# A change to a kernel

A Trainium2 kernel in Tile. Each change is traced through the code before it is run; then its result is given, and at the end why.

## The inputs

From the reference program:

~~~python
D_MODEL = 2048
BATCH = 1
SEQ = 1024
DEPTH = 1
DEC_BATCH = 8
DEC_SEQ = 8
PAST_LEN = 4096
PAGE_SIZE = 128
D_MIX = D_MODEL
HEAD_DIM_A = 64
D_A = (3 * D_MIX) // 8
H_A = D_A // HEAD_DIM_A
D_B = D_MIX // 4
G_B = 4
C_B = D_B // G_B
CHUNK_B = 128
D_C = D_MIX - D_A - D_B
DH_C = 128
H_C = D_C // DH_C
CHUNK_C = 128
CONV_W = 4
PATTERNS = ((128, 1), (512, 4), (2048, 16))
WIN_MAX = 2048
BLK_A = 128
N_BUCKETS = 32
MAX_DIST = 2048
EPS = 1e-6
_SIZES = (D_A, D_A, D_A, D_A, D_B, D_B, D_B, 2 * D_C, D_C, D_C, D_C, H_C, H_C)
D_IN = sum(_SIZES)
SPLIT_IDX = tuple(int(s) for s in np.cumsum(_SIZES)[:-1])
kernel_name = 'hybrid_dilated_gmlp_mlstm_decoder_step'
_first_inputs = setup_inputs
_narrow_inputs = setup_inputs
~~~

The reference program's inputs, by name, type and shape:

~~~text
x_prompt: float32 [1, 1024, 2048]
x_sample: float32 [8, 8, 2048]
c_prompt: float32 [1, 2048]
c_sample: float32 [8, 2048]
cache_k_win: float32 [1, 8, 2048, 12, 64]
cache_v_win: float32 [1, 8, 2048, 12, 64]
state_conv: float32 [1, 8, 3, 1536]
state_C: float32 [1, 8, 6, 128, 128]
state_n: float32 [1, 8, 6, 128]
state_m: float32 [1, 8, 6]
rel_bias: float32 [32, 12]
norm_g: float32 [1, 2048]
ada_w: float32 [1, 2048, 6144]
ada_b: float32 [1, 6144]
w_in: float32 [1, 2048, 8460]
qn_g: float32 [1, 64]
kn_g: float32 [1, 64]
sgu_g: float32 [1, 512]
sgu_w: float32 [1, 4, 128, 128]
sgu_b: float32 [1, 4, 128]
conv_w: float32 [1, 4, 1536]
conv_b: float32 [1, 1536]
f_bias: float32 [1, 6]
i_bias: float32 [1, 6]
hn_g: float32 [1, 768]
w_out: float32 [1, 2048, 2048]
~~~

## The kernel

This version passes the check below. Parts that the changes do not touch are left out, as marked.

~~~python
import math
from collections import deque
from contextlib import ExitStack
import numpy as np
import concourse.bass as bass
import concourse.tile as tile
from concourse import mybir
FT = mybir.dt.float32
FR = mybir.dt.float32r
I32 = mybir.dt.int32
AF = mybir.ActivationFunctionType
OP = mybir.AluOpType
AX = mybir.AxisListType
D = 2048
NPR = 1024
NB = 8
NT = 8
NSM = NB * NT
TOK = NPR + NSM
CH = ((0, 384), (384, 384), (768, 320))
BLK = ((0, 128, 256), (0, 128, 256), (0, 128, 192))
KT = 16
HA, HC, GB = 12, 6, 4
EPS = 1e-6
NEG = -1.0e30
LB = 1376
CSC = 128 ** -0.5
def _tiles():
    t = [("vb", g) for g in range(GB)]
    t += [("va", 0), ("va", 1), ("va", 4), ("va", 5)]
    for h in range(HC):
        t += [("vc", h), ("oc", h), ("zc", h), ("qc", h), ("kc", h)]
    t += [("va", 2), ("va", 3), ("ka", 0), ("ka", 1), ("qa", 0), ("qa", 1)]
    for g in range(GB):
        t += [("ub", g), ("zb", g)]
    t += [("ka", 2), ("ka", 3), ("qa", 2), ("qa", 3)]
    t += [("ka", 4), ("ka", 5), ("qa", 4), ("qa", 5)]
    t += [("za", p) for p in range(6)]
    return t
TILES = _tiles()
_OFF = {}
# ... lines 42 to 46 left out
_FIELDS = (
# ... lines 48 to 51 left out
FO = {}
# ... lines 53 to 56 left out
NCST = _o
class Weights:
    def __init__(self, nc, pool, jobs):
        self.nc, self.pool, self.jobs = nc, pool, jobs
        self.raw, self.parts = {}, {}
        self.nd = self.ns = self.n = 0
    def dma_to(self, j):
        while self.nd <= min(j, len(self.jobs) - 1):
            src, nk = self.jobs[self.nd]
            t = self.pool.tile([128, 512], FT, tag="wraw", name="wraw", bufs=4)
            d = t[:, :nk * 128]
            self.nc.sync.dma_start(d.rearrange("p (j c) -> p j c", j=2) if len(src.shape) == 3 else d, src)
            self.raw[self.nd] = t
            self.nd += 1
    def split_to(self, j):
        while self.ns <= min(j, len(self.jobs) - 1):
            self.dma_to(self.ns)
            n = self.jobs[self.ns][1] * 128
            raw = self.raw.pop(self.ns)
            wh = self.pool.tile([128, 512], FR, tag="wh", name="wh", bufs=4)
            wl = self.pool.tile([128, 512], FR, tag="wl", name="wl", bufs=4)
            self.nc.scalar.copy(wh[:, :n], raw[:, :n])
            self.nc.gpsimd.tensor_tensor(wl[:, :n], raw[:, :n], wh[:, :n].bitcast(FT), op=OP.subtract)
            self.parts[self.ns] = (wh, wl)
            self.ns += 1
    def get(self, ahead=True):
        j = self.n
        self.n += 1
        if ahead:
            self.split_to(j + 2)
            self.dma_to(j + 5)
        return self.parts.pop(j)
def body(tc, I, O):
    nc = tc.nc
    V, S, T, G, SP = nc.vector, nc.scalar, nc.tensor, nc.gpsimd, nc.sync
    stack = ExitStack()
    PS = bass.MemoryType.PSUM
    def pool(name, st=None, **kw):
        return (st or stack).enter_context(tc.tile_pool(name=name, **kw))
    cp = pool("consts", bufs=1)
# ... lines 97 to 101 left out
    bgs = ExitStack()
    bgp = pool("bgp", bgs, bufs=1, space=PS)
    def slot(name, dt=FT):
        return up.tile([128, TOK], dt, tag="s", name=name)
    def et(name="e"):
        return ev.tile([128, 388], FT, tag="e", name=name, bufs=7)
    def bank(name="bg"):
        return bgp.tile([128, 512], FT, tag="bg", name=name, bufs=4)
# ... lines 110 to 117 left out
    def dap(t, off, ap):
        return bass.AP(tensor=t.tensor, offset=t.offset + off, ap=ap)
    hp, lp, stores = deque(), deque(), deque()
    state = {"acc": 0.0, "rate": 1.0}
    def later(f, n=3):
        stores.append([n, f])
    def step(q):
        while q:
            try:
                next(q[0])
                return True
            except StopIteration:
                q.popleft()
        return False
    def age():
        for s in stores:
            s[0] -= 1
        while stores and stores[0][0] <= 0:
            stores.popleft()[1]()
    def drain(q):
        while step(q):
            age()
    def tick():
        age()
        step(hp)
        state["acc"] += state["rate"]
        while state["acc"] >= 1.0:
            state["acc"] -= 1.0
            step(lp)
    def weave(*gens):
        gens = deque(gens)
        while gens:
            g = gens.popleft()
            try:
                next(g)
                gens.append(g)
                yield
            except StopIteration:
                pass
    def flush():
        while stores:
            stores.popleft()[1]()
    cst = cp.tile([128, NCST], FT, name="cst")
    SP.dma_start(cst, I["cst"])
    def C(name, a=None, b=None, rows=128, r0=0):
        o, w = FO[name]
        a = 0 if a is None else a
        b = w if b is None else b
        return cst[r0:r0 + rows, o + a:o + b]
    ident = C("ident")
    def rsqrt(out, a, p, shape, tag):
        t = ev.tile([128, 32], FT, tag="rs", name="rs", bufs=2)
        n = int(np.prod(shape[1:]))
        t = t[:p, :n]
        if len(shape) == 3:
            t = t.rearrange("p (a b) -> p a b", a=shape[1])
        V.tensor_scalar(out.bitcast(I32), a.bitcast(I32), -0.5, 1597463007.0, op0=OP.mult, op1=OP.add)
        for _ in range(3):
            V.tensor_tensor(t, out, out, op=OP.mult)
            V.scalar_tensor_tensor(t, t, -0.5, a, op0=OP.mult, op1=OP.mult)
            V.scalar_tensor_tensor(out, t, 1.5, out, op0=OP.add, op1=OP.mult)
    NST = 4
    win, wout = I["win"], I["wout"]
    def wsrc(t, i, k0, nk):
        return t[i, :, k0 * 128:(k0 + nk) * 128]
    jobs = []
# ... lines 184 to 189 left out
    KA = list(range(10, 16)) + list(range(6, 10))
    KB = list(range(6))
    for dm in range(KT):
        jobs += [(wsrc(wout, dm, k0, nk), nk) for k0, nk in ((10, 4), (14, 2), (6, 4))]
    for dm in range(KT):
        jobs += [(wsrc(wout, dm, k0, nk), nk) for k0, nk in ((0, 4), (4, 2))]
    W = Weights(nc, wp, jobs)
    def products(ps, n, wh, wl, rows, t0, first, last):
        for i, (rh, rl) in enumerate(rows):
            a = slice(i * 128, (i + 1) * 128)
            T.matmul(ps[:, :n], wh[:, a], rh[:, t0:t0 + n], start=first and i == 0, stop=False)
            T.matmul(ps[:, :n], wh[:, a], rl[:, t0:t0 + n], start=False, stop=False)
            T.matmul(ps[:, :n], wl[:, a], rh[:, t0:t0 + n], start=False, stop=last and i == len(rows) - 1)
    ND9 = 9
    gate = cp.tile([128, KT, ND9], FT, name="gate")
    sel = cp.tile([96, 128], FR, name="sel")
    knew = cp.tile([128, 2, 2, NSM], FT, name="knew")
    qg8 = cp.tile([128, 1], FT, name="qg8")
    V.tensor_scalar(qg8, C("qg"), 0.125, None, op0=OP.mult)
    t = et("sel")
    SP.dma_start(t[:96, :128], I["sel"][:96])
    V.tensor_copy(sel, t[:96, :128])
    st0 = ExitStack()
    s0 = pool("start", st0, bufs=1)
    def big(name, p=128):
        return s0.tile([p, TOK], FT, tag="big", name=name, bufs=5)
    def token_sums(ps, sq, first, last):
        for c, (t0, n) in enumerate(CH):
            T.matmul(ps[32 * c:32 * c + 32, :n], C("ones").to_broadcast([128, 32]), sq[:, t0:t0 + n], start=first,
                     stop=last, skip_group_check=True)
    def token_rsqrt(ps, n, out, wait):
        t = et("ts")
        S.copy(t[0:64, :384], ps[0:64, :384])
        S.copy(t[64:96, :320], ps[64:96, :320])
        yield
        ps = bank("tr")
# ... lines 226 to 228 left out
        T.transpose(ps[:, 256:288], t[64:96, 192:320], ident[64:96, 64:96])
        ss, rs = et("ss")[:, 0:9], et("rs9")[:, 0:9]
        V.tensor_scalar(ss.rearrange("p (c j) -> p j c", c=3), ps[:, :288].rearrange("p (j c x) -> p j c x", j=3, c=3)[:, :, :, 0],
                        1.0 / n, EPS, op0=OP.mult, op1=OP.add)
# ... lines 233 to 235 left out
        for c, (t0, n) in enumerate(CH):
# ... lines 237 to 241 left out
    csp = s0.tile([128, KT, 32], FT, name="csp")
# ... lines 243 to 247 left out
    V.tensor_scalar(c9, c9, 0.5, None, op0=OP.mult)
    V.scalar_tensor_tensor(c9, ctt, 1.0, c9, op0=OP.add, op1=OP.mult)
# ... lines 250 to 256 left out
    def ada_dma(n):
        while ada_n[0] < min(n, 12 * 8):
            g, i = divmod(ada_n[0], 8)
            if g == 0:
                h, i = divmod(i, 4)
                t = s0.tile([128, 4, 256], FT, tag="ad", name="ad", bufs=4)
                SP.dma_start(t, I["adaw"][0].rearrange("p (k c) -> p k c", k=KT)[:, 4 * i:4 * i + 4, 256 * h:256 * h + 256])
            else:
                t = s0.tile([128, 2, 512], FT, tag="ad", name="ad", bufs=4)
                SP.dma_start(t, I["adaw"][g, :, 1024 * i:1024 * i + 1024].rearrange("p (k c) -> p k c", k=2))
            adr.append(t)
            ada_n[0] += 1
    used = [0]
    def ada_set(ps, s_):
        ada_dma(used[0] + 4)
        for i in range(2):
            t = adr.popleft()
            for r in range(2):
                j = 2 * i + r
                T.matmul(ps[32 * j:32 * j + 32, :], csp[:, 4 * s_ + j, :], t[:, r, :], start=(s_ == 0), stop=(s_ == 3),
                         skip_group_check=True)
        used[0] += 2
    def ada_half(k):
        ps = bank("ad")
# ... lines 281 to 293 left out
    def ada_sum(ps, n=2):
        t = [et("at")[:, :256] for _ in range(n)]
        for i in range(n):
            S.copy(t[i], ps[:, 256 * i:256 * i + 256])
        return t
    def ada_turn(t):
        ps = bank("at")
        n = 2 * len(t)
        for r in range(n):
            T.transpose(ps[:, 128 * r:128 * r + 128], t[r // 2][:, 128 * (r % 2):128 * (r % 2) + 128], ident)
        s = ev.tile([128, 4, ND9], FT, tag="ads", name="ads", bufs=2)
        V.tensor_reduce(s[:, :n], ps[:, :128 * n].rearrange("p (r q x) -> p r x q", r=n, q=4)[:, :, 0:ND9, :], axis=AX.X,
                        op=OP.add)
        return s
# ... lines 308 to 310 left out
    ps = bank("st")
# ... lines 312 to 318 left out
    rbc = s0.tile([128, TOK], FT, tag="big", name="rbc", bufs=5)
# ... lines 320 to 322 left out
    def scaled(k, eng):
        eng.tensor_tensor(xs[k], xs[k], rbc, op=OP.mult)
    def modulation(k, nk, ads):
        md = ev.tile([128, 2, 2, ND9], FT, tag="md", name="md", bufs=2)
        a4 = ads.rearrange("p (k s) r -> p k s r", k=2)[:, :nk]
        def row(name, k0):
            return C(name, k0, k0 + nk)[:, :, None].to_broadcast([128, nk, ND9])
        m = md[:, :nk]
        V.tensor_tensor(m[:, :, 0, :], a4[:, :, 0, :], row("adab", k), op=OP.add)
        V.tensor_tensor(m[:, :, 1, :], a4[:, :, 1, :], row("adab", KT + k), op=OP.add)
        V.scalar_tensor_tensor(m[:, :, 1, :], m[:, :, 1, :], 1.0, row("ng", k), op0=OP.add, op1=OP.mult)
        return [md[:, i] for i in range(nk)]
    def modulate(k, md, t0=0, t1=TOK):
        x = xs[k]
        if t0 == 0:
            hH.append(slot("hH", FR))
        a = slice(t0, min(t1, NPR))
        V.tensor_scalar(x[:, a], x[:, a], md[:, 1, 0:1], md[:, 0, 0:1], op0=OP.mult, op1=OP.add)
        if t1 == TOK:
            x3 = x[:, NPR:].rearrange("p (b t) -> p b t", b=NB)
            V.tensor_tensor(x3, x3, md[:, 1, 1:9][:, :, None].to_broadcast([128, NB, NT]), op=OP.mult)
            V.tensor_tensor(x3, x3, md[:, 0, 1:9][:, :, None].to_broadcast([128, NB, NT]), op=OP.add)
        S.copy(hH[k][:, t0:t1], x[:, t0:t1])
    def modulate_low(k, t0=0, t1=TOK, eng=V):
        if t0 == 0:
            hL.append(slot("hL", FR))
        eng.tensor_tensor(hL[k][:, t0:t1], xs[k][:, t0:t1], hH[k][:, t0:t1].bitcast(FT), op=OP.subtract)
    def ada_group(g):
        ps = bank("ad")
# ... lines 352 to 391 left out
    def big(name, p=128):
        return s0.tile([p, TOK], FT, tag="big", name=name, bufs=5)
    ifw = []
    def gate_weights():
        raw = s0.tile([128, 1024], FT, tag="ad", name="ifr", bufs=4)
        SP.dma_start(raw[:, :512], I["wif"])
        w = s0.tile([128, KT, 2, 32], FR, tag="ad", name="ifw", bufs=4)
        r3 = raw[:, :512].rearrange("p (k c) -> p k c", k=KT)
        S.copy(w[:, :, 0, :], r3)
        V.tensor_tensor(w[:, :, 1, :], r3, w[:, :, 0, :].bitcast(FT), op=OP.subtract)
        ifw.append(w)
# ... lines 403 to 422 left out
    def high(ks, c):
        t0, n = CH[c]
        for k in ks:
            modulate(k, md01[k], t0, t0 + n)
    def low(ks, c):
        t0, n = CH[c]
        for k in ks:
            modulate_low(k, t0, t0 + n, G if k else V)
# ... lines 431 to 433 left out
    for k in range(2):
        for c, (t0, n) in enumerate(CH):
            for j in range(NST):
                ps = mm.tile([128, 512], FT, tag="mm", name="mm")
# ... lines 438 to 462 left out
    AT = [{0: (1,), 3: (1,), 5: (1,), 6: (1,), 7: (1, 2), 8: (1,), 10: (2,)} for _ in range(8)]
    AT[1] = {0: (1,), 2: (1,), 3: (1,), 5: (1,), 6: (1,), 7: (1,), 8: (1,), 9: (1, 2), 11: (2,)}
    AT[6] = {0: (1,), 2: (1,), 4: (1,), 5: (1,), 7: (1,), 8: (1,)}
    for g in range(1, 8):
        u = 0
        for jj in range(2):
            wh, wl = W.get()
            for jt in range(2):
                j = 2 * jj + jt
                a = slice(256 * jt, 256 * jt + 256)
                for c, (t0, n) in enumerate(CH):
                    ps = mm.tile([128, 512], FT, tag="mm", name="mm")
# ... lines 475 to 487 left out
    def ada_gates():
        for g in range(8, 12):
            yield from ada_group(g)
    def column(j, handler, during=None):
        ps = [None] * 3
        for q in range(4):
            wh, wl = W.get()
            for c, (t0, n) in enumerate(CH):
                if q == 0:
                    ps[c] = mm.tile([128, 512], FT, tag="mm", name="mm")
                products(ps[c], n, wh, wl, [(hH[k], hL[k]) for k in range(4 * q, 4 * q + 4)], t0, q == 0, q == 3)
                if q == 3:
                    handler(c, ps[c], t0, n)
                tick()
            if during is not None:
                during(q)
    col = {x: i for i, x in enumerate(TILES)}
    nat = cp.tile([128, 9, 4, HC], FT, name="nat")
    wcb = cp.tile([128, HC, 16], FT, name="wcb")
    s_m = cp.tile([HC, NB], FT, name="smt")
    p_m = cp.tile([HC, 1], FT, name="pmt")
    ift = []
    def gate_column():
        ift.append(big("ift"))
        R, w = ift[0], ifw[0]
        for c, (t0, n) in enumerate(CH):
            ps = mm.tile([128, 512], FT, tag="mm", name="mm")
            for k in range(KT):
                T.matmul(ps[0:64, :n], w[:, k].rearrange("p s c -> p (s c)"), hH[k][:, t0:t0 + n], start=(k == 0),
                         stop=False, skip_group_check=True)
                T.matmul(ps[0:32, :n], w[:, k, 0, :], hL[k][:, t0:t0 + n], start=False, stop=(k == KT - 1),
                         skip_group_check=True)
            S.copy(R[0:64, t0:t0 + n], ps[0:64, :n])
    def gates_prep():
        R = ift[0]
        for c, (t0, n) in enumerate(CH):
# ... lines 524 to 529 left out
        m9 = s0.tile([HC, 3, NB, 9], FT, name="m9")
        mp = s0.tile([HC, 3, 16], FT, name="mp")
# ... lines 532 to 535 left out
        V.tensor_scalar(t2, t2, 1.0, None, op0=OP.add)
        S.activation(t2, t2, AF.Ln)
        yield
        V.scalar_tensor_tensor(lf, lf, 0.0, t2, op0=OP.min, op1=OP.subtract)
# ... lines 540 to 542 left out
        V.tensor_tensor_scan(bh, t2, lf, 0.0, op0=OP.mult, op1=OP.add)
# ... lines 544 to 559 left out
        V.tensor_tensor(ng, bh, mt, op=OP.subtract)
# ... lines 561 to 571 left out
            def v3(x):
                return x[:, view].rearrange("p (c t) -> p c t", t=k)
# ... lines 574 to 589 left out
        ps = bank("nt")
# ... lines 591 to 595 left out
    def h_va(p):
        def nat_v(c, t, n):
            yield
            ps = bank("vn")
            for j in range((n + 127) // 128):
                w = min(128, n - 128 * j)
                T.transpose(ps[:w, 128 * j:128 * j + 128], t[:, 128 * j:128 * j + w], ident)
            o = et("vo")
            yield
            full = n // 128
            S.copy(o[:, :128 * full], ps[:, :128 * full])
            r0 = CH[c][0]
            later(lambda: SP.dma_start(
                O["p_v"][r0:r0 + 128 * full, 128 * p:128 * p + 128].rearrange("(j t) d -> t j d", t=128),
                o[:, :128 * full].rearrange("t (j d) -> t j d", d=128)))
            if n % 128:
                S.copy(o[:NSM, 128 * full:128 * full + 128], ps[:NSM, 128 * full:128 * full + 128])
                later(lambda: SP.dma_start(O["s_v"][:, 128 * p:128 * p + 128], o[:NSM, 128 * full:128 * full + 128]))
            yield
        def f(c, ps, t0, n):
            while len(hp) > 1:
                step(hp)
            t = et("va")
            S.copy(t[:, :n], ps[:, :n])
            hp.append(nat_v(c, t, n))
        return f
    gate_column()
    lp.append(weave(gates_prep(), ada_gates()))
    state["rate"] = 1.0
    for p in (0, 1, 4, 5):
        column(col["va", p], h_va(p))
    drain(lp)
    flush()
    st0.close()
    def rms(cc, g, emit):
        yield
        ps = bank("rq")
        for c, (t0, n) in enumerate(CH):
            T.matmul(ps[32 * c:32 * c + 32, :n], C("half"), cc[c][1][:, :n], start=True, stop=True, skip_group_check=True)
        a = cc[0][1]
        V.tensor_scalar(a[0:64, :384], ps[0:64, :384], 1.0 / 64, EPS, op0=OP.mult, op1=OP.add)
        V.tensor_scalar(a[64:96, :320], ps[64:96, :320], 1.0 / 64, EPS, op0=OP.mult, op1=OP.add)
        V.memset(a[64:96, 320:384], 1.0)
        y, t = et("y")[:96, :384], et("t")[:96, :384]
        a = a[:96, :384]
        V.tensor_scalar(y.bitcast(I32), a.bitcast(I32), -0.5, 1597463007.0, op0=OP.mult, op1=OP.add)
        for i in range(3):
            if i < 2:
                yield
            V.tensor_tensor(t, y, y, op=OP.mult)
            V.scalar_tensor_tensor(t, t, -0.5, a, op0=OP.mult, op1=OP.mult)
            V.scalar_tensor_tensor(y, t, 1.5, y, op0=OP.add, op1=OP.mult)
        yh, yc = (ev.tile([128, 388], FR, tag="e", name=x, bufs=7)[:96, :384] for x in ("yh", "yc"))
        yield
        S.copy(yh, y)
        yield
        V.scalar_tensor_tensor(yc, y, C("low", rows=96), yh.bitcast(FT), op0=OP.mult, op1=OP.subtract)
        yield
        for c, (t0, n) in enumerate(CH):
            raw = cc[c][0]
            ps = bank("rb")
            r = slice(32 * c, 32 * c + 32)
            T.matmul(ps[:, :n], sel[r, :], yc[r, :n], start=True, stop=True)
            V.scalar_tensor_tensor(raw[:, :n], raw[:, :n], g, ps[:, :n], op0=OP.mult, op1=OP.mult)
            emit(c, raw, t0, n)
            yield
    qst_ = []
    def h_qka(p, isk):
        qd, i = divmod(p, 2)
        def emit(c, t, t0, n):
            npr = n if c < 2 else n - NSM
            dst = O["p_k"][128 * p:128 * p + 128, t0:t0 + npr] if isk else qD[p, :, t0:t0 + npr]
            later(lambda: SP.dma_start(dst, t[:, :npr]), 2)
            if c < 2:
                return
            if isk:
                V.tensor_copy(knew[:, qd % 2, i, :], t[:, npr:n])
                later(lambda: SP.dma_start(O["s_k"][128 * p:128 * p + 128, :], t[:, npr:n]), 2)
                return
            for h in range(2):
                a = slice(64 * h, 64 * h + 64)
                o = 16 * i + 8 * h
                V.tensor_copy(qst_[0][a, qd % 2, i, :, o:o + 8], t[a, npr:n].rearrange("p (b t) -> p b t", b=NB))
        cc = []
        def f(c, ps, t0, n):
            if c == 0:
                drain(hp)
            raw, sq = et("raw"), et("sq")
            S.copy(raw[:, :n], ps[:, :n])
            S.activation(sq[:, :n], ps[:, :n], AF.Square)
            cc.append((raw, sq))
            if c == 2:
                hp.append(rms(cc, C("kg") if isk else qg8, emit))
        return f
    st1 = ExitStack()
    mp_ = pool("mlstm", st1, bufs=1)
    cw = mp_.tile([128, 12, 4], FT, name="cw")
    cb = mp_.tile([128, 12], FT, name="cb")
    V.tensor_scalar(cw, C("convw").rearrange("p (a b) -> p a b", a=12), 0.5, None, op0=OP.mult)
    V.tensor_scalar(cb, C("convb"), 0.5, None, op0=OP.mult)
    hg4 = mp_.tile([128, HC], FT, name="hg4")
    V.tensor_scalar(hg4, C("hng"), 0.25, None, op0=OP.mult)
    sconv = mp_.tile([128, 12, NB, 3], FT, name="sconv")
    SP.dma_start(sconv, I["sconv"])
    pcv = mp_.tile([128, 12, 3], FT, name="pcv")
    scv = mp_.tile([128, 12, NB, 3], FT, name="scv")
    pnt = mp_.tile([128, HC], FT, name="pnt")
    snt = mp_.tile([128, HC, NB], FT, name="snt")
    mt_ = {}
    def mtile(name, bufs):
        return mp_.tile([128, TOK], FT, tag=name, name=name, bufs=bufs)
    def h_v(h):
        def f(c, ps, t0, n):
            if c == 0:
                mt_["v", h] = mtile("vT", 2)
            S.copy(mt_["v", h][:, t0:t0 + n], ps[:, :n])
        return f
    def h_o(h):
        def f(c, ps, t0, n):
            if c == 0:
                mt_["g", h] = mtile("gT", 2)
            g = mt_["g", h][:, t0:t0 + n]
            S.activation(g, ps[:, :n], AF.Tanh, scale=0.5)
            G.tensor_scalar(g, g, 1.0, None, op0=OP.add)
        return f
    def h_z(h):
        def f(c, ps, t0, n):
            g = mt_["g", h][:, t0:t0 + n]
            t = et("tz")
            S.activation(t[:, :n], ps[:, :n], AF.Tanh, scale=0.5)
            V.scalar_tensor_tensor(t[:, :n], t[:, :n], 1.0, ps[:, :n], op0=OP.add, op1=OP.mult)
            G.tensor_tensor(g, g, t[:, :n], op=OP.mult)
        return f
    def h_qk(h, isk):
        m = h + HC * isk
        keep = {}
        def f(c, ps, t0, n):
# ... lines 733 to 736 left out
            R = et("R")
# ... lines 738 to 743 left out
            if c == 2:
                Rs = ev.tile([128, NB, 11], FT, tag="Rs", name="Rs", bufs=1)
                S.copy(Rs[:, :, 3:], ps[:, npr:n].rearrange("p (b t) -> p b t", b=NB))
            u, t = et("u"), et("t")
            S.activation(u[:, :npr], R[:, 0:npr], AF.Identity, scale=cw[:, m, 0:1], bias=cb[:, m:m + 1])
            for j in range(1, 4):
                V.scalar_tensor_tensor(u[:, :npr], R[:, j:j + npr], cw[:, m, j:j + 1], u[:, :npr],
                                       op0=OP.mult, op1=OP.add)
            if c == 2:
                V.tensor_copy(pcv[:, m, :], R[:, npr:npr + 3])
                V.tensor_copy(Rs[:, :, 0:3], sconv[:, m])
                us = u[:, npr:n].rearrange("p (b t) -> p b t", b=NB)
                V.tensor_scalar(us, Rs[:, :, 0:NT], cw[:, m, 0:1], cb[:, m:m + 1], op0=OP.mult, op1=OP.add)
                for j in range(1, 4):
                    V.scalar_tensor_tensor(us, Rs[:, :, j:j + NT], cw[:, m, j:j + 1], us, op0=OP.mult, op1=OP.add)
                V.tensor_copy(scv[:, m], Rs[:, :, 8:11])
            S.activation(t[:, :n], u[:, :n], AF.Tanh)
            V.scalar_tensor_tensor(dst[:, t0:t0 + n], t[:, :n], 1.0, u[:, :n], op0=OP.add, op1=OP.mult)
        return f
    def small(name, shape, bufs=2):
        return mp_.tile(shape, FT, tag=name, name=name, bufs=bufs)
    def mlstm(h):
# ... lines 766 to 771 left out
        for i in range(2):
            c0.append(mp_.tile([128, 4, 129], FT, tag="c0", name="c0", bufs=2))
# ... lines 774 to 786 left out
        def first(c, p):
            a = slice(128 * c, 128 * c + p)
            b1 = bank("b1")
            T.matmul(b1[:p, 0:p], kT[:, a], qT[:, a], start=True, stop=True)
            T.transpose(b1[:p, 128:256], kT[:, a], ident)
            T.transpose(b1[:p, 256:384], vT[:, a], ident)
            return b1
        def second(c, p, b1):
            E = small("E", [128, 128])
            kw = small("kw", [128, 128])
            vn = small("vn", [128, 129])
            a = slice(128 * c, 128 * c + p)
            S.activation(E[:p, :p], ngm[:p, a], AF.Exp, bias=nat[:p, c, 0, h:h + 1])
            V.memset(vn[:p, 128:129], 1.0)
            V.tensor_copy(vn[:p, :128], b1[:p, 256:384])
            S.activation(kw[:p], b1[:p, 128:256], AF.Copy, scale=nat[:p, c, 1, h:h + 1])
            V.scalar_tensor_tensor(E[:p, :p], b1[:p, 0:p], CSC, E[:p, :p], op0=OP.mult, op1=OP.mult)
            return E, kw, vn
        def collect(nd, c, p, b3, tmp):
            if tmp is None:
                V.tensor_copy(nd, b3[:p, 0:128])
                V.tensor_copy(den[:p, c:c + 1], b3[:p, 128:129])
            else:
                V.tensor_tensor(nd, b3[:p, 0:128], tmp[:p, 0:128], op=OP.add)
                V.tensor_tensor(den[:p, c:c + 1], b3[:p, 128:129], tmp[:p, 128:129], op=OP.add)
            S.activation(b3[:p, 0:128], nd, AF.Square, accum_out=ssq[:p, c:c + 1])
# ... lines 813 to 842 left out
        V.tensor_copy(pnt[:, h:h + 1], cn[:, 128:129])
        later(lambda: SP.dma_start(O["p_C"][h], cn[:, 0:128]))
        p = NSM
        b1 = first(8, p)
        b2 = bank("b2")
        for j in range(4):
            for i in range(2):
                T.matmul(b2[32 * i:32 * i + 32, 0:129], qm[:, 160 * i + 32 * j:160 * i + 32 * j + 32], c0[i][:, j, :],
                         start=(j == 0), stop=(j == 3), skip_group_check=True)
        A, kw, vn = second(8, p, b1)
        tmp = small("tmp", [128, 129])
        S.activation(tmp[:p], b2[:p, 0:129], AF.Copy, scale=nat[:p, 8, 2, h:h + 1])
        kv = ev.tile([128, 388], FR, tag="e", name="kvp", bufs=7)
        kwh, vns, kwl = kv[:, 0:128], kv[:, 128:256], kv[:p, 256:384]
        S.copy(kwh[:p], kw[:p])
        S.copy(kwh[p:], kw[:p])
        S.copy(vns[:p], vn[:p, :128])
        yield
        b3 = bank("b3")
        T.matmul(b3[:p, 0:129], A[:p, :p], vn[:p], start=True, stop=True)
        T.matmul(b3[:, 256:264], kw[:p], C("bm01", rows=p), start=True, stop=True)
        V.tensor_tensor(kwl, kw[:p], kwh[:p].bitcast(FT), op=OP.subtract)
        V.tensor_tensor(vns[p:], vn[:p, :128], vns[:p].bitcast(FT), op=OP.subtract)
        collect(nds, 8, p, b3, tmp)
        wcs = wcb[:, h, 8:16]
        V.tensor_tensor(snt[:, h], C("n0", 8 * h, 8 * h + 8), wcs, op=OP.mult)
        V.tensor_tensor(snt[:, h], snt[:, h], b3[:, 256:264], op=OP.add)
        for i in range(2):
            c = c0[i][:, :, 0:128]
            G.tensor_tensor(c, c, wcs[:, 4 * i:4 * i + 4][:, :, None].to_broadcast([128, 4, 128]), op=OP.mult)
            vm = mp_.tile([128, 4, 128], FR, tag="vm", name="vm", bufs=1)
            V.tensor_tensor(vm, vns.bitcast(FT)[:, None, :].to_broadcast([128, 4, 128]),
                            C("bm01", 4 * i, 4 * i + 4)[:, :, None].to_broadcast([128, 4, 128]), op=OP.mult)
            yield
            yield
            b3 = bank("b3")
            v2 = vm.rearrange("p b v -> p (b v)")
            T.matmul(b3, kwh, v2, start=True, stop=False)
            T.matmul(b3, kwl, v2[:p], start=False, stop=True)
            V.tensor_tensor(c, c, b3.rearrange("p (b v) -> p b v", b=4), op=OP.add)
            later(lambda i=i: SP.dma_start(
                O["s_C"][h, :, 4 * i * 128:(4 * i + 4) * 128].rearrange("k (b v) -> k b v", b=4), c0[i][:, :, 0:128]))
        yield
        em = nat[:, :, 3, h]
        sc = small("sc", [128, 9])
        r2 = et("r2")[:, :9]
        V.scalar_tensor_tensor(sc, den, -1.0, den, op0=OP.mult, op1=OP.max)
        V.tensor_tensor(sc, sc, em, op=OP.max)
        V.reciprocal(sc, sc)
        V.tensor_tensor(r2, sc, sc, op=OP.mult)
        V.tensor_tensor(r2, r2, ssq, op=OP.mult)
        V.tensor_scalar(r2, r2, 1.0 / 128, EPS, op0=OP.mult, op1=OP.add)
        rsqrt(den, r2, 128, (128, 9), "m")
        V.tensor_tensor(sc, sc, den, op=OP.mult)
# ... lines 897 to 913 left out
        V.scalar_tensor_tensor(gT[:, NPR:], b1[:, 0:NSM], hg4[:, h:h + 1], gT[:, NPR:], op0=OP.mult, op1=OP.mult)
        later(lambda: SP.dma_start(yD[10 + h], gT))
        yield
    state["rate"] = 1.15
# ... lines 918 to 923 left out
        column(col["kc", h], h_qk(h, 1))
        lp.append(mlstm(h))
    for p in range(2, 4):
        column(col["va", p], h_va(p))
    column(col["ka", 0], h_qka(0, True))
    drain(lp)
    later(lambda: (SP.dma_start(O["p_conv"], pcv), SP.dma_start(O["s_conv"], scv),
                   SP.dma_start(O["p_n"], pnt), SP.dma_start(O["s_n"], snt)))
    flush()
    st1.close()
    st2 = ExitStack()
    gp = pool("sgu", st2, bufs=1)
    wT = gp.tile([128, GB, 128], FT, name="wT")
    wTs = gp.tile([NSM, GB, NSM], FT, name="wTs")
    bbc = gp.tile([128, GB, 128], FT, name="bbc")
# ... lines 939 to 942 left out
    def gt(name):
        return gp.tile([128, TOK], FT, tag="g", name=name, bufs=7)
    def sgu():
# ... lines 946 to 954 left out
        ps = bank("st")
# ... lines 956 to 966 left out
        for g in range(GB):
            vn = gt("vnat")
            vs = gp.tile([NSM, 128], FT, tag="vs", name="vs", bufs=2)
# ... lines 970 to 996 left out
    def h_ub(g):
        def f(c, ps, t0, n):
            while g not in ms:
                step(lp)
            m = ms[g][:, t0:t0 + n]
            V.scalar_tensor_tensor(m, ps[:, :n], 0.5, m, op0=OP.mult, op1=OP.mult)
        return f
    def h_zb(g):
        def f(c, ps, t0, n):
            m = ms[g][:, t0:t0 + n]
            t = et("tz")
            S.activation(t[:, :n], ps[:, :n], AF.Tanh, scale=0.5)
            V.scalar_tensor_tensor(t[:, :n], t[:, :n], 1.0, ps[:, :n], op0=OP.add, op1=OP.mult)
            G.tensor_tensor(m, m, t[:, :n], op=OP.mult)
            if c == 2:
                later(lambda: SP.dma_start(yD[6 + g], ms.pop(g)))
        return f
# ... lines 1014 to 1027 left out
    ap_ = pool("samp", st3, bufs=1)
    SW = 1288
    kv = [(x, qd, hf, i) for qd in range(3) for hf in range(2) for x in ("ck", "cv") for i in range(5)]
    kvq, kvn = deque(), [0, 0]
    def kv_dma(n):
        while kvn[0] < min(n, len(kv)):
            x, qd, hf, i = kv[kvn[0]]
            t = ap_.tile([128, 4, 512], FT, tag="k", name="kv", bufs=3)
            SP.dma_start(t, I[x][qd, hf, i].rearrange("p (b c) -> p b c", b=4))
            kvq.append(t)
            kvn[0] += 1
    def kv_get():
        kvn[1] += 1
        kv_dma(kvn[1] + 2)
        return kvq.popleft()
    def sample(qd):
        while hp:
            yield
        bt = ap_.tile([128, SW], FT, tag="bt", name="bt", bufs=1)
        bA = ap_.tile([128, 96], FT, tag="bA", name="bA", bufs=1)
        vn = ap_.tile([NSM, 256], FT, tag="vn", name="vn", bufs=1)
# ... lines 1049 to 1060 left out
        for hf in range(2):
            sm = ap_.tile([128, SW], FT, tag="sm", name="sm", bufs=1)
            mx = ap_.tile([128, 6], FT, tag="mx", name="mx", bufs=2)
# ... lines 1064 to 1090 left out
            s64 = ap_.tile([128, NSM], FT, tag="s64", name="s64", bufs=1)
# ... lines 1092 to 1095 left out
            def turn(j):
                ps = bank("sT")
                pt = ap_.tile([128, 256], FT, tag="pt", name="pt", bufs=3)
                if j == 5:
                    T.transpose(ps[:NSM, 0:128], s64, ident)
                    S.copy(pt[:NSM, :128], ps[:NSM, :128])
                else:
                    for x in range(2):
                        T.transpose(ps[:, 128 * x:128 * x + 128], sm[:, 256 * j + 128 * x:256 * j + 128 * x + 128],
                                    ident)
                    S.copy(pt, ps[:, :256])
                return pt
# ... lines 1108 to 1112 left out
            for i in range(5):
                v = kv_get()
                for x in range(2):
                    for b in range(4):
                        T.matmul(os_[32 * b:32 * b + 32, :256], pts[i][:, 128 * x + 32 * b:128 * x + 32 * b + 32],
                                 v[:, b, 256 * x:256 * x + 256], start=(i == 0 and x == 0), stop=False,
                                 skip_group_check=True)
                if i < 4:
                    pts.append(turn(i + 2))
                yield
            for b in range(4):
                T.matmul(os_[32 * b:32 * b + 32, :256], pts[5][:NSM, 32 * b:32 * b + 32], vn, start=False, stop=True,
                         skip_group_check=True)
            ost = ap_.tile([128, 256], FT, tag="ost", name="ost", bufs=1)
            S.copy(ost, os_[:, :256])
            yield
            ps = bank("ot")
            for i in range(2):
                T.transpose(ps[:, 128 * i:128 * i + 128], ost[:, 128 * i:128 * i + 128], ident)
            ob = ap_.tile([128, 2, 4, NT], FT, tag="ob", name="ob", bufs=1)
            for i in range(2):
                o4 = ps[:, 128 * i:128 * i + 128].rearrange("p (b h t) -> p b h t", b=4, h=4)
                for h in range(2):
                    a = slice(64 * h, 64 * h + 64)
                    V.tensor_copy(ob[a, i], o4[a, :, 2 * i + h, :])
            later(lambda ob=ob, hf=hf: SP.dma_start(
                yD[2 * qd:2 * qd + 2, :, NPR + 32 * hf:NPR + 32 * hf + 32].rearrange("i p x -> p i x"),
                ob.rearrange("p i b t -> p i (b t)")), 2)
            yield
    def h_za(p):
        def f(c, ps, t0, n):
            t = et("tz")
            S.activation(t[:, :n], ps[:, :n], AF.Tanh, scale=0.5)
            V.scalar_tensor_tensor(t[:, :n], t[:, :n], 1.0, ps[:, :n], op0=OP.add, op1=OP.mult)
            later(lambda: SP.dma_start(zD[p, :, t0:t0 + n], t[:, :n]), 1)
        return f
# ... lines 1149 to 1157 left out
    def fetch_y(k):
        raws[k] = slot("yraw")
        SP.dma_start(raws[k], yD[k])
        if k < 6:
            zs[k] = tp.tile([128, NSM], FT, tag="zs", name="zs", bufs=2)
            SP.dma_start(zs[k], zD[k, :, NPR:])
    def load_y(k, eng=V):
        raw = raws.pop(k)
        if k < 6:
            V.scalar_tensor_tensor(raw[:, NPR:], raw[:, NPR:], 0.5, zs.pop(k), op0=OP.mult, op1=OP.mult)
        yH[k], yL[k] = slot("yH", FR), slot("yL", FR)
        S.copy(yH[k], raw)
        eng.tensor_tensor(yL[k], raw, yH[k].bitcast(FT), op=OP.subtract)
    def swap(q):
        if q < 3:
            for k in KA[(0, 0, 3)[q]:(0, 3, 7)[q]]:
                load_y(k)
            for k in KA[(0, 3, 7)[q]:(3, 7, 10)[q]]:
                fetch_y(k)
    def swap_last():
        for k in KA[7:]:
            yield
            load_y(k)
# ... lines 1181 to 1193 left out
    NKB = NPR // 128
    def prep(hd):
        E = G if hd else V
        p, i = divmod(hd, 2)
        e = {"p": p, "i": i}
        kr = slot("kr")
        for s_ in range(2):
            SP.dma_start(kr[64 * s_:64 * s_ + 64, :NPR], O["p_k"][64 * hd:64 * hd + 64, :])
        qr = slot("qr")
        for s_ in range(2):
            SP.dma_start(qr[64 * s_:64 * s_ + 64, :NPR], qD[p, 64 * i:64 * i + 64, :])
        e["bt"] = tp.tile([128, 1152], FT, tag="bt", name="btab", bufs=2)
        SP.dma_start(e["bt"], dap(skew, hd * 128 * LB + 127, [[LB - 1, 128], [1, 1152]]))
        vr = slot("vr")
        SP.dma_start(vr[:, :NPR].rearrange("k (b d) -> k b d", d=128),
                     O["p_v"][:, 128 * p:128 * p + 128].rearrange("(b k) d -> k b d", k=128))
        for _ in range(1 if hd else 3):
            yield
        kd, kl = slot("kd", FR), slot("kl", FR)
        S.copy(kd[:, :NPR], kr[:, :NPR])
        E.tensor_tensor(kl[0:64, :NPR], kr[0:64, :NPR], kd[0:64, :NPR].bitcast(FT), op=OP.subtract)
        e["kd"], e["kl"] = kd, kl
        yield
        qs = slot("qs", FR)
        S.copy(qs[:, :NPR], qr[:, :NPR])
        E.tensor_tensor(qs[64:128, :NPR], qr[64:128, :NPR], qs[64:128, :NPR].bitcast(FT), op=OP.subtract)
        e["qs"] = qs
        yield
        vh = slot("vh", FR)[:, :NPR].rearrange("k (b s d) -> k b s d", s=2, d=64)
        vs = vr[:, :NPR].rearrange("k (b s d) -> k b s d", s=2, d=64)[:, :, i, :]
        S.copy(vh[:, :, 0, :], vs)
        G.tensor_tensor(vh[:, :, 1, :], vs, vh[:, :, 0, :].bitcast(FT), op=OP.subtract)
        e["vh"] = vh
        zt = slot("zt")
# ... lines 1228 to 1232 left out
    def at(d, order, f):
        due.append((clk[0] + d, order, f))
    def scores(e, m):
        P = []
        for r in range(2):
            qb = 2 * m + r
            nk = 128 * (qb + 1)
            a = slice(128 * qb, 128 * qb + 128)
            s = tp.tile([128, 256 * (m + 1)], FT, tag=f"P{m}", name="P", bufs=2)
            mx = tp.tile([128, 6], FT, tag="mx", name="mx", bufs=6)
            np_ = 0
            for k0 in range(0, nk, 512):
                w = min(512, nk - k0)
                wide = max(w, 256)
                ps = aps.tile([128, 512], FT, tag="a", name="s", bufs=5)
                T.matmul(ps[:, :wide], e["qs"][:, a], e["kd"][:, k0:k0 + wide], start=True, stop=False)
                T.matmul(ps[:, :wide], e["qs"][0:64, a], e["kl"][0:64, k0:k0 + wide], start=False, stop=True)
                x = k0 + 896 - 128 * qb
                V.tensor_tensor_reduce(s[:, k0:k0 + w], ps[:, :w], e["bt"][:, x:x + w], 1.0,
                                       mx[:, np_ - 1:np_] if np_ else -3.0e38, op0=OP.add, op1=OP.max,
                                       accum_out=mx[:, np_:np_ + 1])
                np_ += 1
                if k0 + 512 < nk:
                    yield
            V.tensor_scalar(mx[:, 2:3], mx[:, np_ - 1:np_], -1.0, None, op0=OP.mult)
            def expo(s=s, mx=mx, nk=nk):
                S.activation(s[:, :nk], s[:, :nk], AF.Exp, bias=mx[:, 2:3], accum_out=mx[:, 3:4])
            def norm(s=s, mx=mx, nk=nk, r=r):
                V.reciprocal(mx[:, 4:5], mx[:, 3:4])
                if r:
                    V.tensor_scalar(s[:, :nk], s[:, :nk], mx[:, 4:5], None, op0=OP.mult)
                else:
                    S.activation(s[:, :nk], s[:, :nk], AF.Copy, scale=mx[:, 4:5])
# ... lines 1266 to 1271 left out
    def turn(e, m, P, po, j):
        pt = aps.tile([128, 512], FT, tag="a", name="pt", bufs=5)
        pH = tp.tile([128, 512], FR, tag="pH", name="pH", bufs=3)
        pL = tp.tile([128, 512], FR, tag="pL", name="pL", bufs=3)
# ... lines 1276 to 1288 left out
    def values(e, m, po, j, pH, pL):
# ... lines 1290 to 1296 left out
        if j == m:
            t = tp.tile([64, 256], FT, tag="t", name="t", bufs=2)
            S.copy(t, po[0][64:128, :256])
            def out():
                V.tensor_tensor(t, po[0][0:64, :256], t, op=OP.add)
                q0 = 256 * m
                V.scalar_tensor_tensor(t, t, 0.5, e["z"][0:64, q0:q0 + 256], op0=OP.mult, op1=OP.mult)
                later(lambda: SP.dma_start(yD[e["p"], 64 * e["i"]:64 * e["i"] + 64, q0:q0 + 256], t), 2)
            at(0, 2, out)
    def all_scores(e):
        for hd in range(HA):
            pg = prep(hd + 1) if hd + 1 < HA else loads(KB[:3])
            nxt = None
            for m in range(4):
                g = scores(e, m)
                while True:
                    try:
                        next(g)
                    except StopIteration as x:
                        P = x.value
# ... lines 1317 to 1332 left out
    def attention():
# ... lines 1334 to 1337 left out
        while scoring is not None or tq or vq or due:
            if vq and vq[0][0] <= clk[0]:
                e, m, po, j, pH, pL = vq.popleft()[1]
                if j == 0:
                    po.append(aps.tile([128, 512], FT, tag="a", name="o", bufs=5))
# ... lines 1343 to 1348 left out
            if tq and tq[0][0] <= clk[0]:
                a = tq.popleft()[1]
                vq.append((clk[0] + 2, a[:2] + a[3:] + turn(*a)))
            todo = sorted((x for x in due if x[0] <= clk[0]), key=lambda x: x[1])
            due[:] = [x for x in due if x[0] > clk[0]]
            for x in todo:
# ... lines 1355 to 1359 left out
    def loads(ks):
        for j, k in enumerate(ks):
            for m in ks[:2] if j == 0 else ks[j + 1:j + 2]:
                fetch_y(m)
            yield
            yield
            load_y(k, G)
    def residual(x, c, ps, t0, n, dm):
        npr = n if c < 2 else n - NSM
        V.scalar_tensor_tensor(x[:, t0:t0 + npr], ps[:, :npr], gate[:, dm, 0:1], x[:, t0:t0 + npr],
                               op0=OP.mult, op1=OP.add)
        if c == 2:
            u = tp.tile([128, NB, NT], FT, tag="u", name="u", bufs=1)
            V.tensor_tensor(u, ps[:, npr:n].rearrange("p (b t) -> p b t", b=NB),
                            gate[:, dm, 1:9][:, :, None].to_broadcast([128, NB, NT]), op=OP.mult)
            x3 = x[:, NPR:].rearrange("p (b t) -> p b t", b=NB)
            V.tensor_tensor(x3, x3, u, op=OP.add)
    def project(pieces, src, dst):
        for dm in range(KT):
            x = tp.tile([128, TOK], FT, tag="x", name="xo", bufs=2)
            SP.dma_start(x, src[dm])
            ps = [None] * 3
            for q, (k0, nk) in enumerate(pieces):
                wh, wl = W.get()
                last = q == len(pieces) - 1
                for c, (t0, n) in enumerate(CH):
                    if q == 0:
                        ps[c] = mm.tile([128, 512], FT, tag="mm", name="mm")
                    for r in range(nk):
                        products(ps[c], n, wh[:, 128 * r:], wl[:, 128 * r:], [(yH[k0 + r], yL[k0 + r])],
                                 t0, q == 0 and r == 0, last and r == nk - 1)
                        if last and r == nk - 1:
# ... lines 1392 to 1395 left out
            if dst is oD or dm < KT - 1:
                later(lambda dm=dm, x=x: SP.dma_start(dst[dm], x), 2)
    hp.append(swap_last())
    lp.append(attention())
# ... lines 1400 to 1407 left out
_INS = ("x_prompt x_sample c_prompt c_sample cache_k_win cache_v_win state_conv state_C state_n state_m rel_bias "
        "norm_g ada_w ada_b w_in qn_g kn_g sgu_g sgu_w sgu_b conv_w conv_b f_bias i_bias hn_g w_out").split()
def _shape_constants():
# ... lines 1411 to 1413 left out
    def bucket(x):
        df = np.maximum(x, 1).astype(f)
        large = 16 + (np.log(df / f(16)) / math.log(2048 / 16) * 16).astype(np.int32)
        return np.where(x < 16, x, np.minimum(large, 31))
# ... lines 1418 to 1429 left out
    bc = (s // 8 == t // 8) & (s <= t)
    c["bcmask"] = np.where(bc, 0.0, NEG).astype(f)
    c["bc01"] = bc.astype(f)
    c["bm01"] = (np.arange(128)[:, None] % 64 // 8 == np.arange(8)[None, :]).astype(f)
    r = np.arange(128)[:, None]
    q = np.arange(32)[None, :]
    c["half"] = ((r // 64 == q % 2) & (q < 4)).astype(f)
    c["low"] = (r % 32 // 2 == 1).astype(f)
    q = np.arange(38)[None, :]
    c["gif"] = np.where(q < 32, (r % 32 == q) & (q < HC), r % 32 == q - 32 + HC).astype(f)
    q = np.arange(16)[None, :]
    c["mN"] = (4 * (q // 8) + r // 32 == q % 8).astype(f)
    q = np.arange(128)[None, :] // 64
    c["sel"] = (r % 32 == 2 + q).astype(f) - (r % 32 == q).astype(f)
    c["ones"] = np.ones((128, 1), f)
    c["mA"] = np.where(r % 8 == np.arange(8)[None, :], 0.0, NEG).astype(f)
    sel = c.pop("sel")
    return c, sel, oh, np.repeat(cadd[None, :], HA, 0)
def kernel(**inputs):
    import concourse.bacc as _bacc
    from concourse.bass_utils import run_bass_kernel_spmd as _run
    x = {n: np.asarray(inputs[n]) for n in _INS}
    f = np.float32
    cc = np.ascontiguousarray
    c, sel, oh, cadd = _shape_constants()
    def cols(a, n):
        return a.reshape(n, 128).T
    def rows(a):
        o = np.zeros((128, a.shape[1]), f)
        o[:a.shape[0]] = a
        return o
    call = np.concatenate([x["c_prompt"], x["c_sample"]], 0)
    c["adab"] = cols(x["ada_b"][0], 48)
    c["ng"] = cols(x["norm_g"][0], KT)
    c["qg"] = np.concatenate([x["qn_g"][0]] * 2)[:, None]
    c["kg"] = np.concatenate([x["kn_g"][0]] * 2)[:, None]
    c["sg"] = cols(x["sgu_g"][0], GB)
    c["convw"] = x["conv_w"][0].reshape(4, 12, 128).transpose(2, 1, 0).reshape(128, 48)
# ... lines 1468 to 1483 left out
    def by_tile(w, n):
        return cc(w.reshape(KT, 128, n, 128).transpose(2, 1, 0, 3).reshape(n, 128, D))
# ... lines 1486 to 1525 left out
    ins = {k: nc.dram_tensor("in_" + k, a.shape, mybir.dt.from_np(a.dtype), kind="ExternalInput").ap()
           for k, a in arrays.items()}
    ous = {k: nc.dram_tensor("out_" + k, s, FT, kind="ExternalOutput").ap() for k, s in outs.items()}
# ... lines 1529 to 1552 left out
~~~

## The check

Each version is built for the chip and then run in the instruction-level simulator with its race detector on. The run must end, and the outputs must be finite and agree with the reference within bounds. A version can fail by a data race, a semaphore race, a deadlock, NaN or inf, wrong values, a read of memory that it has not written, or a refusal by the build. The simulator fills memory that was never written with NaN and refuses most reads of bytes that still belong to an earlier tile. Tile gives a tile its slot at its first write; tiles of one tag take their slots in the order in which the code first writes them, while other ready work may be reordered; a deadlock over slots is found when the kernel is built.

## Change 1, to the kernel above

~~~diff
--- before.py
+++ after.py
@@ -202,13 +202,9 @@
             T.matmul(ps[:, :n], wl[:, a], rh[:, t0:t0 + n], start=False, stop=last and i == len(rows) - 1)
     ND9 = 9
     gate = cp.tile([128, KT, ND9], FT, name="gate")
-    sel = cp.tile([96, 128], FR, name="sel")
     knew = cp.tile([128, 2, 2, NSM], FT, name="knew")
     qg8 = cp.tile([128, 1], FT, name="qg8")
     V.tensor_scalar(qg8, C("qg"), 0.125, None, op0=OP.mult)
-    t = et("sel")
-    SP.dma_start(t[:96, :128], I["sel"][:96])
-    V.tensor_copy(sel, t[:96, :128])
     st0 = ExitStack()
     s0 = pool("start", st0, bufs=1)
     def big(name, p=128):
@@ -627,6 +623,10 @@
     drain(lp)
     flush()
     st0.close()
+    sel = pool("qk", bgs, bufs=1).tile([96, 3, 128], FR, name="sel")
+    t = et("sel")
+    SP.dma_start(t[:96, :384], I["sel"][:96])
+    V.tensor_copy(sel, t[:96, :384].rearrange("p (c x) -> p c x", c=3))
     def rms(cc, g, emit):
         yield
         ps = bank("rq")
@@ -654,8 +654,7 @@
         for c, (t0, n) in enumerate(CH):
             raw = cc[c][0]
             ps = bank("rb")
-            r = slice(32 * c, 32 * c + 32)
-            T.matmul(ps[:, :n], sel[r, :], yc[r, :n], start=True, stop=True)
+            T.matmul(ps[:, :n], sel[:, c, :], yc[:, :n], start=True, stop=True)
             V.scalar_tensor_tensor(raw[:, :n], raw[:, :n], g, ps[:, :n], op0=OP.mult, op1=OP.mult)
             emit(c, raw, t0, n)
             yield
@@ -698,7 +697,6 @@
     sconv = mp_.tile([128, 12, NB, 3], FT, name="sconv")
     SP.dma_start(sconv, I["sconv"])
     pcv = mp_.tile([128, 12, 3], FT, name="pcv")
-    scv = mp_.tile([128, 12, NB, 3], FT, name="scv")
     pnt = mp_.tile([128, HC], FT, name="pnt")
     snt = mp_.tile([128, HC, NB], FT, name="snt")
     mt_ = {}
@@ -756,7 +754,7 @@
                 V.tensor_scalar(us, Rs[:, :, 0:NT], cw[:, m, 0:1], cb[:, m:m + 1], op0=OP.mult, op1=OP.add)
                 for j in range(1, 4):
                     V.scalar_tensor_tensor(us, Rs[:, :, j:j + NT], cw[:, m, j:j + 1], us, op0=OP.mult, op1=OP.add)
-                V.tensor_copy(scv[:, m], Rs[:, :, 8:11])
+                V.tensor_copy(sconv[:, m], Rs[:, :, 8:11])
             S.activation(t[:, :n], u[:, :n], AF.Tanh)
             V.scalar_tensor_tensor(dst[:, t0:t0 + n], t[:, :n], 1.0, u[:, :n], op0=OP.add, op1=OP.mult)
         return f
@@ -853,7 +851,7 @@
         tmp = small("tmp", [128, 129])
         S.activation(tmp[:p], b2[:p, 0:129], AF.Copy, scale=nat[:p, 8, 2, h:h + 1])
         kv = ev.tile([128, 388], FR, tag="e", name="kvp", bufs=7)
-        kwh, vns, kwl = kv[:, 0:128], kv[:, 128:256], kv[:p, 256:384]
+        kwh, vns, kwl = kv[:, 0:128], kv[:, 128:256], kv[:, 256:384]
         S.copy(kwh[:p], kw[:p])
         S.copy(kwh[p:], kw[:p])
         S.copy(vns[:p], vn[:p, :128])
@@ -861,7 +859,8 @@
         b3 = bank("b3")
         T.matmul(b3[:p, 0:129], A[:p, :p], vn[:p], start=True, stop=True)
         T.matmul(b3[:, 256:264], kw[:p], C("bm01", rows=p), start=True, stop=True)
-        V.tensor_tensor(kwl, kw[:p], kwh[:p].bitcast(FT), op=OP.subtract)
+        for r in (slice(0, p), slice(p, 128)):
+            V.tensor_tensor(kwl[r], kw[:p], kwh[:p].bitcast(FT), op=OP.subtract)
         V.tensor_tensor(vns[p:], vn[:p, :128], vns[:p].bitcast(FT), op=OP.subtract)
         collect(nds, 8, p, b3, tmp)
         wcs = wcb[:, h, 8:16]
@@ -878,7 +877,7 @@
             b3 = bank("b3")
             v2 = vm.rearrange("p b v -> p (b v)")
             T.matmul(b3, kwh, v2, start=True, stop=False)
-            T.matmul(b3, kwl, v2[:p], start=False, stop=True)
+            T.matmul(b3, kwl, v2, start=False, stop=True)
             V.tensor_tensor(c, c, b3.rearrange("p (b v) -> p b v", b=4), op=OP.add)
             later(lambda i=i: SP.dma_start(
                 O["s_C"][h, :, 4 * i * 128:(4 * i + 4) * 128].rearrange("k (b v) -> k b v", b=4), c0[i][:, :, 0:128]))
@@ -927,7 +926,7 @@
         column(col["va", p], h_va(p))
     column(col["ka", 0], h_qka(0, True))
     drain(lp)
-    later(lambda: (SP.dma_start(O["p_conv"], pcv), SP.dma_start(O["s_conv"], scv),
+    later(lambda: (SP.dma_start(O["p_conv"], pcv), SP.dma_start(O["s_conv"], sconv),
                    SP.dma_start(O["p_n"], pnt), SP.dma_start(O["s_n"], snt)))
     flush()
     st1.close()
@@ -1123,7 +1122,7 @@
             for b in range(4):
                 T.matmul(os_[32 * b:32 * b + 32, :256], pts[5][:NSM, 32 * b:32 * b + 32], vn, start=False, stop=True,
                          skip_group_check=True)
-            ost = ap_.tile([128, 256], FT, tag="ost", name="ost", bufs=1)
+            ost = ap_.tile([128, 256], FT, tag="pt", name="ost", bufs=3)
             S.copy(ost, os_[:, :256])
             yield
             ps = bank("ot")
@@ -1211,7 +1210,7 @@
             yield
         kd, kl = slot("kd", FR), slot("kl", FR)
         S.copy(kd[:, :NPR], kr[:, :NPR])
-        E.tensor_tensor(kl[0:64, :NPR], kr[0:64, :NPR], kd[0:64, :NPR].bitcast(FT), op=OP.subtract)
+        E.tensor_tensor(kl[:, :NPR], kr[:, :NPR], kd[:, :NPR].bitcast(FT), op=OP.subtract)
         e["kd"], e["kl"] = kd, kl
         yield
         qs = slot("qs", FR)
@@ -1246,7 +1245,7 @@
                 wide = max(w, 256)
                 ps = aps.tile([128, 512], FT, tag="a", name="s", bufs=5)
                 T.matmul(ps[:, :wide], e["qs"][:, a], e["kd"][:, k0:k0 + wide], start=True, stop=False)
-                T.matmul(ps[:, :wide], e["qs"][0:64, a], e["kl"][0:64, k0:k0 + wide], start=False, stop=True)
+                T.matmul(ps[:, :wide], e["qs"][:, a], e["kl"][:, k0:k0 + wide], start=False, stop=True)
                 x = k0 + 896 - 128 * qb
                 V.tensor_tensor_reduce(s[:, k0:k0 + w], ps[:, :w], e["bt"][:, x:x + w], 1.0,
                                        mx[:, np_ - 1:np_] if np_ else -3.0e38, op0=OP.add, op1=OP.max,
@@ -1364,6 +1363,7 @@
             yield
             yield
             load_y(k, G)
+    CO = ((0, 512), (512, 320), (832, 256))
     def residual(x, c, ps, t0, n, dm):
         npr = n if c < 2 else n - NSM
         V.scalar_tensor_tensor(x[:, t0:t0 + npr], ps[:, :npr], gate[:, dm, 0:1], x[:, t0:t0 + npr],
@@ -1382,7 +1382,7 @@
             for q, (k0, nk) in enumerate(pieces):
                 wh, wl = W.get()
                 last = q == len(pieces) - 1
-                for c, (t0, n) in enumerate(CH):
+                for c, (t0, n) in enumerate(CO):
                     if q == 0:
                         ps[c] = mm.tile([128, 512], FT, tag="mm", name="mm")
                     for r in range(nk):
@@ -1444,6 +1444,7 @@
     c["ones"] = np.ones((128, 1), f)
     c["mA"] = np.where(r % 8 == np.arange(8)[None, :], 0.0, NEG).astype(f)
     sel = c.pop("sel")
+    sel = np.concatenate([np.where(r // 32 == i, sel, 0.0).astype(f) for i in range(3)], 1)
     return c, sel, oh, np.repeat(cadd[None, :], HA, 0)
 def kernel(**inputs):
     import concourse.bacc as _bacc
~~~

### Trace

1. Hunks in order.
   - `sel` leaves pool `consts`, along with its early `et("sel")`, DMA and copy.
   - `sel` returns after `st0.close()` as `[96, 3, 128]` FR in new pool `qk` on stack `bgs`, through 384 columns of an `e` tile.
   - `rms`: the matmul takes `sel[:, c, :]` and `yc[:, :n]` (K=96) in place of 32-row slices.
   - `scv` is dropped. `sconv[:, m]` is overwritten and stored to `O["s_conv"]`.
   - `mlstm`: `kwl` grows to 128 rows, written by two subtracts. The matmul uses all of `v2`.
   - `sample`: `ost` moves to tag `pt`, bufs=3.
   - `prep`/`scores`: `kl` is written and read on 128 partitions.
   - `project`: chunks `CO` replace `CH`.
   - Host: `sel` becomes three masked copies side by side.

2. Host `sel`. `r` is `np.arange(128)[:, None]` at that point, since it is last set before `half`. The list is built from the old 128x128 `sel` before the name is rebound, giving 128x384. Block i is nonzero only on rows 32i to 32i+31. `I["sel"][:96]` is 96x384 and matches `t[:96, :384]`, and the `e` tile has 388 columns. The copy view `p (c x) -> p c x` with c=3 gives [96,3,128], equal to `sel`. Block order agrees with index `c`.

3. The matmul now contracts 96 rows. Does a never-written or NaN element meet a zero weight? For c=0, n=384, rows 64:96 of `yc` need columns 320:384. `a[64:96, :320]` is written from PSUM and `V.memset(a[64:96, 320:384], 1.0)` covers the rest. `a[0:64, :384]` is written as well. The PSUM reads stay within what the three matmuls wrote: 384, 384 and 320 columns on 32 rows each, with the 32 columns of `half` as M. Columns q>=4 of `half` are zero, so those sums are 0, `a` is EPS, and y is about 1000: finite. `y`, `yh` and `yc` cover 96x384. For c=2, n=320. The value is row 32c+2+q minus row 32c+q, that is (y-yh)+yh, as before. The other blocks add finite times zero. Closed by the memset line.

4. Who writes `sel` before its first read? The printed reader is `rms`, defined after the new block and first reached through `column(col["ka", 0], ...)`, which comes later. `token_rsqrt` is partly left out and no guess is made about it. The staging tile takes one of seven `e` slots. After `drain(lp)` and `flush()`, at most a `nat_v` generator is pending in `hp`, and it holds one already written tile. Its later `et("vo")` needs one more. The DMA and copy of `sel` wait on none of these, so no slot cycle forms.

5. Pool life and space. `bgs` also holds `bgp`, from which `rms` takes `bank("rq")`, so `qk` lives as long as every `rms` that gets a bank. The closing lines of `bgs` are left out, so its order against `st3` cannot be checked. During `st0`, `consts` shrinks by 512 B. During `st1` the sum is +1536 - 512 - 1152 (12*8*3*4 for `scv`) = -128 B. With `samp` open it is +1536 - 512 - 1024 (`ost`) = 0. With `sgu` alone it is +1024 B, a small growth whose total cannot be formed.

6. `sconv` in place. Is old state read after being overwritten? In the c==2 branch, `V.tensor_copy(Rs[:, :, 0:3], sconv[:, m])` comes first, then the taps read `Rs`, then `V.tensor_copy(sconv[:, m], Rs[:, :, 8:11])`. Shapes are [128,8,3] on both sides. m = h + 6*isk takes 0..11 once each, so no later column rereads an overwritten m. The write-after-read on one tile is tracked by the framework. All twelve are written before the store, since the `kc` and `qc` columns for all heads precede it. The store is traced before `st1.close()` by `flush()`.

7. `kwl`. With p=64 the loop writes `kwl[0:64]` and `kwl[64:128]` from `kw[:64]` and `kwh[:64]`. Both SBUF inputs start in quadrant 0, so this is not the two-quadrant input pair that the Trainium skill's VectorE page warns of; only the output starts at 64. The next instruction, `V.tensor_tensor(vns[p:], ...)`, also has both inputs at 0. Columns 256:384 of `kv` overlap neither `kwh` (0:128) nor `vns` (128:256). The second matmul reads `kwl` as [128,128] and `v2` as [128,512], and `vm` is written on all partitions from `vns`, whose two halves are both written. Is the sum right? Rows 0:64 give kwl*vh and rows 64:128 give kwl*vl, since `bm01` repeats modulo 64. The first matmul gives kwh*(vh+vl). The total is the full product; the new term is the true low-low term, not a doubled one. The output is 512 fp32, one bank.

8. `ost` in tag `pt`. Could three slots be too few? The visible appends are `turn(i + 2)` for i=0..3, so turns 0 and 1 come before the loop (in left-out lines). By rotation, turns 0..5 occupy slots 0,1,2,0,1,2. `ost` is the seventh tile and wants slot 0, held by turn 3. Its matmuls are `pts[3]` at i=3, already traced. `pts[5]` is read before `S.copy(ost, os_[:, :256])`. `ost` is read by two transposes in the same half, before the next half's `turn(0)` in generator order. Nothing that `ost` waits for depends on `ost`. Size is 1024 B, as for `pt`. `ost` is fully written; the turn-5 tile is written and read only on [:64, :128]. No stale read and no cycle.

9. `kl`. Are rows 64:128 of its inputs written? `kr` is loaded for `s_` 0 and 1 with the same K rows, and `kd[:, :NPR]` is copied on all rows. So both halves of `kl` hold the low part of K. `qs` rows 0:64 are q high; rows 64:128 are overwritten with q low. The first matmul gives (qh+ql)*kh and the second now gives (qh+ql)*kl, so the addition is again ql*kl. Reads end at k0+wide: for k0=0, w=128 it is 256; for qb=4, k0=512, wide=256 it is 768; the last is 1024. All lie inside `[:, :NPR]`. For hd>0 the subtract is on GpSimd, with SBUF operands only; both inputs start at partition 0 and come from DMA and ScalarE.

10. `CO`. 0+512=512, 512+320=832, 832+256=1088=TOK. The widest chunk is 512 fp32 = 2048 B, exactly one bank, at the one-matmul limit. In `residual`, c=2 has n=256 and npr=192, so the prompt part ends at 832+192=1024=NPR. The sample part is `ps[:, 192:256]`, 64 columns as 8x8. For c=0 and c=1, npr=n. There are still three chunks, so `ps = [None] * 3`, the count of `mm` tiles and the trip count are unchanged. Could the loop still index by `CH`? The printed `products` call passes `t0, n` of the loop; lines 1392 to 1395 are left out and are not guessed at. `CO` is bound in `body` before `project` runs.

11. Weighing. Each visible rewrite preserves its result: three widen a contraction with correct or zero-weighted terms, two share storage after the last read, and one rechunks with matching edges. The riskiest new access is `yc[:, :n]` over 96 rows in `rms`, closed by `V.memset(a[64:96, 320:384], 1.0)`. What remains open is the unseen close of `bgs` and the 1 KiB in the `sgu` phase. The forecast is a pass.

Verdict before the run: it passes the check (chance of passing: 87 in 100).

### Result

The version passed the check.

## Why change 1 passed

A near version was refused by the build:

~~~text
ValueError: Not enough space for pool "mlstm" with 40.53125 kb per partition, max_allocated=0 in MemoryType.SB. There was 39.5625 kb per partition left
  Pool allocated at kernel.py:95
  line 1533, in kernel: body(tc, ins, ous)
  line 1408, in body: stack.close()
~~~

From that version to this one:

~~~diff
--- before.py
+++ after.py
@@ -698,5 +698,4 @@
     SP.dma_start(sconv, I["sconv"])
     pcv = mp_.tile([128, 12, 3], FT, name="pcv")
-    scv = mp_.tile([128, 12, NB, 3], FT, name="scv")
     pnt = mp_.tile([128, HC], FT, name="pnt")
     snt = mp_.tile([128, HC, NB], FT, name="snt")
@@ -756,5 +755,5 @@
                 for j in range(1, 4):
                     V.scalar_tensor_tensor(us, Rs[:, :, j:j + NT], cw[:, m, j:j + 1], us, op0=OP.mult, op1=OP.add)
-                V.tensor_copy(scv[:, m], Rs[:, :, 8:11])
+                V.tensor_copy(sconv[:, m], Rs[:, :, 8:11])
             S.activation(t[:, :n], u[:, :n], AF.Tanh)
             V.scalar_tensor_tensor(dst[:, t0:t0 + n], t[:, :n], 1.0, u[:, :n], op0=OP.add, op1=OP.mult)
@@ -928,5 +927,5 @@
     column(col["ka", 0], h_qka(0, True))
     drain(lp)
-    later(lambda: (SP.dma_start(O["p_conv"], pcv), SP.dma_start(O["s_conv"], scv),
+    later(lambda: (SP.dma_start(O["p_conv"], pcv), SP.dma_start(O["s_conv"], sconv),
                    SP.dma_start(O["p_n"], pnt), SP.dma_start(O["s_n"], snt)))
     flush()
@@ -1124,5 +1123,5 @@
                 T.matmul(os_[32 * b:32 * b + 32, :256], pts[5][:NSM, 32 * b:32 * b + 32], vn, start=False, stop=True,
                          skip_group_check=True)
-            ost = ap_.tile([128, 256], FT, tag="ost", name="ost", bufs=1)
+            ost = ap_.tile([128, 256], FT, tag="pt", name="ost", bufs=3)
             S.copy(ost, os_[:, :256])
             yield
~~~

It holds because the `mlstm` phase asks for less SBUF than the kernel before change 1 and, with `ost` moved to tag `pt`, the phase with `samp` open asks for no more. Moving `sel` into pool `qk` with three blocks costs 3 × 128 × 4 = 1536 B per partition and frees 512 B in `consts`, a net 1024 B. Pool `mlstm` opens while `qk` is live.

The near version kept `scv`. Its message asks for 40.53125 kb with 39.5625 kb left, so it was short by 0.96875 kb, or 992 B. Undoing the 1024 B growth would have left 32 B spare.

Dropping `scv = mp_.tile([128, 12, NB, 3], FT, name="scv")` returns 12 × 8 × 3 × 4 = 1152 B. That covers the 992 B and likely leaves 160 B. The deciding rule, that a pool must fit in what is left per partition, comes from the message.

The values survive because `V.tensor_copy(Rs[:, :, 0:3], sconv[:, m])` reads the old state before `V.tensor_copy(sconv[:, m], Rs[:, :, 8:11])` overwrites it. Each `m = h + HC * isk` is a separate column block, and `O["s_conv"]` is stored from `sconv` after `drain(lp)`. A chip run is not run.

The trace in hindsight. The forecast was right. Step 5 decided it: "+1536 - 512 - 1152" is indeed -128 B in the `mlstm` phase; step 6 closed the in-place reuse.

Step 4 is false in "at most a `nat_v` generator is pending". `while len(hp) > 1` leaves one, the append makes two, and the following `tick()` only advances the first; `drain(lp)` steps `lp`. Two remain, for chunks 1 and 2. The one for chunk 1 has already traced the transposes of its `va` tile and has yet to write its `vo` tile; the one for chunk 2 has not yet traced the reads of its `va` tile. Its claim that the staging tile waits on nothing also rested on left-out `lp` work.

Step 8 inferred turns 0 and 1 from left-out lines. The pass settles the doubts about the 1 KiB in the `sgu` phase and the unseen close of `bgs`.

To carry over. When a change moves an enlarged constant into a pool that is live beside a nearly full phase pool, add up the bytes of each phase. When storage is reused to pay for it, check that the old contents are read before the overwrite.
